# A change to a kernel

A Trainium2 kernel in raw Bass. Each change is traced through the code before it is run; then its result is given, and at the end why.

## The inputs

From the reference program:

~~~python
D_MODEL = 1024
BATCH = 1
SEQ = 512
DEPTH = 1
CTX_LEN = 256
GRID_W = 64
EPS = 1e-6
HEAD_DIM = 64
ROPE_THETA = 10000.0
ATT_HEADS = 8
ATT_KV_HEADS = 2
ATT_GROUP = ATT_HEADS // ATT_KV_HEADS
WINDOW = 128
ATT_BLOCK = 128
ATT_Q_W = ATT_HEADS * HEAD_DIM
ATT_KV_W = ATT_KV_HEADS * HEAD_DIM
SSM_HEADS = 8
SSM_HEAD_DIM = 64
SSM_INNER = SSM_HEADS * SSM_HEAD_DIM
SSM_GROUPS = 2
SSM_STATE = 64
SSM_CONV = 3
SSM_CHUNK = 128
SSM_BC_W = SSM_GROUPS * SSM_STATE
SSM_XBC_W = SSM_INNER + 2 * SSM_BC_W
DT_MIN = 0.001
DT_MAX = 0.1
FNET_GROUPS = 8
FNET_GROUP_DIM = 64
FNET_WIDTH = FNET_GROUPS * FNET_GROUP_DIM
SCONV_WIDTH = 512
SCONV_K = 3
N_BRANCHES = 4
BRANCH_W = 512
IN_SIZES = (ATT_Q_W, ATT_KV_W, ATT_KV_W, SSM_INNER, SSM_XBC_W, 2 * SSM_HEADS, FNET_WIDTH, 3 * SCONV_WIDTH)
IN_PROJ_W = sum(IN_SIZES)
N_EXPERTS = 32
N_EXPERT_GROUPS = 8
EXPERTS_PER_GROUP = N_EXPERTS // N_EXPERT_GROUPS
TOP_K = 2
D_EXPERT = 512
EXPERT_BLOCK = 128
~~~

The reference program's inputs, by name, type and shape:

~~~text
x: float32 [1, 512, 1024]
c: float32 [1, 1024]
ctx: float32 [1, 256, 1024]
c_ctx: float32 [1024]
norm1_w: float32 [1, 1024]
norm2_w: float32 [1, 1024]
w_ada: float32 [1, 1024, 6144]
b_ada: float32 [1, 6144]
w_in: float32 [1, 1024, 4112]
attn_sink: float32 [1, 8]
ssm_conv_w: float32 [1, 3, 768]
ssm_conv_b: float32 [1, 768]
ssm_dt_bias: float32 [1, 2, 8]
ssm_a_log: float32 [1, 2, 8]
ssm_d: float32 [1, 8]
ssm_norm_w: float32 [1, 512]
sconv_w: float32 [1, 3, 512]
w_gate: float32 [1, 1024, 4096]
b_gate: float32 [1, 4096]
w_branch: float32 [1, 4, 512, 1024]
w_o: float32 [1, 1024, 1024]
w_router: float32 [1024, 32]
router_bias: float32 [32]
moe_w1: float32 [1, 32, 1024, 512]
moe_w3: float32 [1, 32, 1024, 512]
moe_w2: float32 [1, 32, 512, 1024]
final_norm_w: float32 [1024]
~~~

## The kernel

This version passes the check below. Parts that the changes do not touch are left out, as marked.

~~~python
from contextlib import ExitStack
import numpy as np
import concourse.bass as bass
from concourse import mybir
F32 = mybir.dt.float32
FR = mybir.dt.float32r
I32 = mybir.dt.int32
U32 = mybir.dt.uint32
ALU = mybir.AluOpType
ACT = mybir.ActivationFunctionType
AX = mybir.AxisListType
P = 128
D, KD = 1024, 8
S, NCH = 512, 4
SC, NCC = 256, 2
EPS = 1e-6
NEG = -1.0e30
HD = 64
NE, NG, EPG = 32, 8, 4
BLK = 128
SLOTS = 3
MAXH = 2 * S // (BLK // 2 + 1)
MAXU = SLOTS * MAXH
UNIT = 4096
TILE = 1024
RING, HI_RING = 5, 3
ROUNDS = MAXU // SLOTS
HALF = BLK // 2
NTAB = 2 * (MAXU + 6)
UM = 3 * NTAB
UM_N = UM + 5
EARLY = 2
E0 = NE // 2
VD = P + 16
NCOS = S // 2 + 1
C_ID, C_LE, C_GE, C_LT, C_GT, C_ONE, C_PERM, C_BD, C_MASK = 0, 128, 256, 384, 512, 640, 768, 896, 1152
C_N = C_MASK + 7 * 128
Q_G1, Q_G2, Q_GF, Q_BADA, Q_BG, Q_CW, Q_CB, Q_SW, Q_SN, Q_C, Q_EPS, Q_EPS4, Q_ZERO, Q_IOTA, Q_DUMP, Q_DST = (
    0, 8, 16, 24, 72, 104, 122, 128, 140, 144, 160, 161, 162, 163, 164, 165)
Q_SUM = 173
Q_N = 175
R_DTB, R_ALOG, R_D, R_SINK, R_RB, R_IE, R_IG, R_IB, R_IH = 0, 16, 32, 40, 48, 80, 112, 120, 248
R_N = 376
MIX_ORDER = (3, 2, 0, 1)
def timeline():
# ... lines 46 to 48 left out
    def tile(*jobs):
        nonlocal t, macc
        t += [*jobs, ("macc", macc)]
        if macc > 4 and macc % 4 == 1:
            t += [("mod", macc // 4)]
        macc += 1
# ... lines 55 to 73 left out
    def attention():
        nonlocal att_step
        h, att_step = att_step, att_step + 1
        even = h % 2 == 0
        return ([("O", h // 2 - 2)] * (even and h >= 4) + [("T", h - 2)] * (2 <= h < 34) + [("S", h // 2)] * (even and h < 32))
# ... lines 79 to 86 left out
    def side():
        nonlocal point
        point += 1
        if point % 2 == 1 and att_step < 35:
            return attention()
        if ssm and (point % 2 == 0 or point % 4 == 3 or len(ssm) < 5):
            return [x for x in [ssm.pop(0)] if x]
        return []
    for i, n in enumerate(MIX_ORDER):
        if i == 3:
            t += [x for x in ssm if x]
            ssm = []
        for d in range(8):
            t += [("gate", n, d)] + side() + side() + [("proj", n, d)] + side() + side()
    for d in range(8):
        t += [("wo", d)] + ([("sw",)] if d == 4 else []) + ([("rtk", d - 2)] if d > 1 else [])
    t += [("rtk", 6), ("ssq2",), ("rtk", 7), ("rt",)] + [("h2tr", c) for c in range(NCH)] + [("g2",), ("cnt",), ("pick", 0), ("bexp",), ("pick", 1),
                                                                   ("up0",), ("tab",)]
    return t
def tile_of(s):
    k = s[0]
    if k in ("xbc", "xbcc"):
        return "xbc", s[1]
    if k in ("k", "kc"):
        return (k[0],)
    if k in ("fu", "q", "cg", "sx", "bg", "zk", "gate", "wo", "macc"):
        return s
    if k == "proj":
        return "branch", s[1], s[2] // 2
    return None
def is_split(x):
    return x[0] != "macc" and x[:2] != ("branch", MIX_ORDER[0])
def tile_order():
# ... lines 120 to 133 left out
        if x[0] != "macc":
            soonest = need[x] = min(need[x], soonest)
    return sorted(order, key=lambda x: need[x]), last
ROT3 = {"xbc", "xbcc", "k", "kc", "vc", "fu", "q", "rot", "cg", "sx", "bg", "wo"}
def bank_plan(steps):
    used, plan, rot = {}, {}, 0
    for s in steps:
        k = s[0]
        if k in ROT3:
            b = rot % 3
            rot += 1
        elif k in ("gate", "proj", "O"):
            b = ("gate", "proj", "O").index(k)
        elif k == "S":
            b = 3
        elif k == "sw":
            b = 3
        elif k == "h2tr":
            b = 3 + s[1] % 2 * 2
        elif k == "V":
            b = 5 - s[1] % 2 * 5
        elif k == "T":
            b = 5
        elif k == "F":
            b = 2 + s[1] % 2 * 5
        elif k in ("xtr", "btr", "ytr"):
            b = 3 + s[1] % 2 * 4
        elif k in ("G", "y") and s[1] >= 2:
            b = 3
        elif k == "seg" and s[1] >= 2 and s[3]:
            b = 5
        elif k == "ssq2" or s == ("mod", 0):
            b = 0
        elif k in ("ssq", "ssqc"):
            b = 3
        elif k in ("ynorm", "macc", "zk", "rtk", "dt", "csq"):
            continue
        elif k in ("mr", "v"):
# ... lines 172 to 187 left out
        plan[s] = (b, used[b])
# ... lines 189 to 192 left out
def head(h):
    blk, g, j = h // 8, h % 2, h // 2 % 4
    if blk == 0:
        return blk, g, j, [0, 1, 4, 5], 3 * P
    keys = [4, 5] + [c for c in (blk - 1, blk, blk + 1) if c < NCH]
    return blk, g, j, keys, 0
def hd_index(h):
    return h % 2 * 4 + h // 2 % 4
def sq_tile(d):
    return 0 if d == 0 else 3 if d == KD - 1 else 1 + d % 2
def chunk_cols(c):
    return c * P if c < NCH else S + 2 + (c - NCH) * P
class Tally:
    def __init__(self, eng):
        self.eng, self.count, self.last = eng, {}, None
    def __call__(self, sem, value=None):
        n = self.count.get(sem.name, 0) + 1 if value is None else value
        self.count[sem.name] = n
        self.last = (sem, n)
        return sem, 1
    def settle(self):
        if self.last:
            self.eng.wait_ge(*self.last)
            self.last = None
def build(nc, xT, ctxT, adaw, stream, consts, cossin, dft, cols, rows, wv, wrt, umap, wa, wb, w2, h2d, ybuf, gfin, out):
    ctx = ExitStack()
    BASE = 16512
    def at(name, off, shape, dt=F32):
        return nc.alloc_sbuf_tensor_at(name, shape, dt, offset=BASE + off)
# ... lines 222 to 242 left out
    V = at("V", 65536, [P, 2, NCH * 256])
    E = at("E", 65536, [P, 2, S])
# ... lines 245 to 261 left out
    WV = at("WV", 130240, [P, KD, VD])
# ... lines 263 to 274 left out
    H = at("H", 177344, [P, KD, S])
    CT = at("CT", 193728, [P, C_N])
    o = 193728 + C_N * 4
    def up(n):
        return (n + 31) // 32 * 32
    QC = at("QC", o, [P, Q_N]); o += up(Q_N * 4)
    RW = at("RW", o, [P, R_N]); o += up(R_N * 4)
# ... lines 282 to 296 left out
    PT = [at("PT0", 73728 + 7680, [P, 640]), at("PT1", o, [P, 640])]; gf_at.append(o); o += 2560
# ... lines 298 to 300 left out
    hA = at("hA", 131072, [P, KD, S])
    h2t = at("h2t", 114688, [P, NCH, D])
    m0 = SLOTS * 3 * UNIT * 4
# ... lines 304 to 307 left out
    WR = at("WR", m0, [P, KD, NE]); m0 += 1024
# ... lines 309 to 320 left out
    w32 = at("w32", m0, [P, NCH, NE]); m0 += 512
    w32b = at("w32b", m0, [P, NCH, NE]); m0 += 512
    g8 = at("g8", m0, [P, 6, NCH, 8]); m0 += 768
    sml = at("sml", m0, [P, 16, NCH]); m0 += 256
    cnt = at("cnt", m0, [P, 4, NE]); m0 += 512
    ucat = at("ucat", m0, [P, 4, 2 * NE]); m0 += 1024
    slotf = at("slotf", m0, [P, 2, NCH]); m0 += 32
    wts = at("wts", m0, [P, 2, NCH]); m0 += 32
    bex = at("bex", m0, [P, 2 * NE]); m0 += 256
    bec = at("bec", m0, [P, 2]); m0 += 32
    step = at("step", m0, [P, 2 * NE]); m0 += 256
    brow = at("brow", m0, [1, P], I32); m0 += 512
    nbk = at("nbk", m0, [1, 2], I32); m0 += 32
    sde = at("sde", m0, [P, 4]); sv = at("sv", m0 + 64, [P, NCH, EARLY]); m0 += 32
    sdt = at("sdt", m0 + 32, [P, NCH, EARLY]); m0 += 64
    bpf = at("bpf", m0, [P, 4, 8]); m0 += 128
    bpi = at("bpi", m0, [P, 2, 8], I32); m0 += 64
    tabd = at("tabd", m0, [P, NTAB], U32); m0 += up(NTAB * 4)
    tabt = at("tabt", m0, [P, NTAB], U32); m0 += up(NTAB * 4)
    idx = at("idx", m0, [P, 4], U32); m0 += 32
    xr = [at(f"xr{h}", m0 + 2048 * h, [P, S]) for h in range(2)]; m0 += 4096
    ohs = at("ohs", m0 - 4096, [P, NCH, EARLY * HALF])
    pa = at("pa", m0, [P, NCH + 1, NE])
    oneb = at("oneb", m0 + 4096, [P, 8, NTAB]); onep = at("onep", m0 + 4096 + up(8 * NTAB * 4), [P, 8, BLK])
    xs_ = [at(f"xs_{h}", m0 + 2048 + 2048 * h, [P, S]) for h in range(2)]
    ysb = [at(f"ysb{h}", m0 + 6144 + 2048 * h, [P, S]) for h in range(2)]
    sg = [at(f"sg{h}", m0 + 10240 * h, [P, S // 2]) for h in range(2)]
    at_ = [at(f"at_{h}", m0 + 1024 + 10240 * h, [P, S // 2]) for h in range(2)]; m0 += 12288
    assert m0 <= 177344, m0
    gat = at("gat", 0, [P, 2, NCH, D])
    fin = at("fin", 32768, [P, NCH, D])
    sq3 = at("sq3", 49152, [P, D])
    orow = at("orow", 53248, [P, NCH, D])
    rs3 = at("rs3", 69632, [P, 5, NCH])
    dgw = at("dgw", 69760, [P, 2, NCH, P])
    def weights_at(j, k):
        return ering[:, j, (0, 2, 1)[k] if j == SLOTS - 1 else k, :]
    psum = ctx.enter_context(nc.psum_tensor("psum", [P, 8, 512], F32))
    def bk(b, n=1):
        return psum[:, b:b + n, :].rearrange("p b n -> p (b n)")
    steps = timeline()
    plan = bank_plan(steps)
    full = [ctx.enter_context(nc.semaphore(f"bank_full{i}")) for i in range(8)]
    empty = [ctx.enter_context(nc.semaphore(f"bank_read{i}")) for i in range(8)]
    def sem(name):
        return ctx.enter_context(nc.semaphore(name))
# ... lines 367 to 373 left out
    x_again, wr_in, um_in = sem("x_again"), sem("wr_in"), sem("um_in")
# ... lines 375 to 391 left out
    w_in = [[sem(f"w_in{j}_{k}") for k in range(3)] for j in range(SLOTS)]
# ... lines 393 to 420 left out
    def branch_of(n):
        return {3: scT, 2: uT, 0: attT, 1: ssmT}[n]
    def branch_done(eng, n):
        job_read(eng, {3: ("bg", 3), 2: ("F", 3), 0: ("O", 15), 1: ("ytr", 3)}[n])
    def place(x):
        return ada_ring[:, raw_index[x] % 2, :] if x[0] == "macc" else ring[:, raw_index[x] % RING, :]
    def hi_place(x):
        return ring_hi[:, hi_slot[x], :]
    def lo_place(x):
        return ring_lo[:, raw_index[x] % RING, :]
    def arrived(eng, x):
        n = 2 if x[0] == "macc" else RING
        i = raw_index[x]
        eng.wait_ge((ada_tile if x[0] == "macc" else tile_in)[i % n], 16 * (i // n + 1))
    def released(eng, x):
        s = last_use[x]
        if s[0] == "macc":
            eng.wait_ge(macc_ready, s[1] + 1)
        elif s[0] == "zk" and s[1] < 3:
            eng.wait_ge(zk_done, s[1] + 1)
        else:
            job_full(eng, ("z", 3) if s[0] == "zk" else s)
    def job_full(eng, s):
        b, n = plan[s]
        eng.wait_ge(full[b], n)
    def job_read(eng, s):
        b, n = plan[s]
        eng.wait_ge(empty[b], n)
    def claim(eng, s):
        b, n = plan[s]
        if n > 1:
            eng.wait_ge(empty[b], n - 1)
        return b
# ... lines 454 to 459 left out
    def _(sp):
# ... lines 461 to 468 left out
        for i, x in enumerate(order):
# ... lines 470 to 478 left out
            sp.dma_start(place(x), stream[i]).then_inc((ada_tile if ada_side else tile_in)[j], 16)
            if x == ("wo", 2):
                job_full(sp, ("gate", MIX_ORDER[-1], 7))
                job_full(sp, ("proj", MIX_ORDER[-1], 7))
                sp.dma_start(WR[:, :, :], wrt).then_inc(wr_in, 16)
                sp.dma_start(um[:, :], umap).then_inc(um_in, 16)
                sp.dma_start(H[:, :, :], xT).then_inc(x_again, 16)
                sp.wait_ge(merge_done, 32)
                for q in range(2):
                    sp.dma_start(gfr[q][:, :], gfin[:, q * S:q * S + S]).then_inc(gf_in, 16)
            if x == ("xbc", 0):
                sp.dma_start(WV[:, :, :], wv).then_inc(wv_in, 16)
            if x == ("xbc", 1):
                sp.dma_start(hcx[:, :, :], ctxT).then_inc(c_in, 16)
                sp.dma_start(CT[:, :], consts).then_inc(const_in, 16)
            if x == ("xbc", 2):
                sp.dma_start(cs[:, :, :], cossin).then_inc(cs_in, 16)
            if x == ("fu", 2):
                job_full(sp, ("kc",))
                sp.dma_start(dftm[:, :, :], dft).then_inc(dft_in, 16)
        weights = (wa, wb, w2)
        def early(u, k):
            sp.dma_start(weights_at(u, k), weights[k][E0 + u]).then_inc(w_in[u][k], 16)
        def chosen(j, k, e):
            sp.dma_start(weights_at(j, k), weights[k][bass.ds(e, 1), :, :].rearrange("a p n -> (a p) n")
                         ).then_inc(w_in[j][k], 16)
        sp.wait_ge(merge_done, 32)
        early(0, 2)
        early(1, 1)
        early(1, 2)
        job_full(sp, ("wo", KD - 1))
        early(0, 0)
        early(0, 1)
        early(1, 0)
        for c in range(NCH):
            job_read(sp, ("h2tr", c))
            sp.dma_start(h2d[c * P:(c + 1) * P, :], h2t[:, c, :]).then_inc(h2_out, 16)
        job_full(sp, ("bexp",))
        sp.wait_ge(route_done, 1)
        job_full(sp, ("g2",))
        e = sp.value_load(brow[0:1, EARLY:EARLY + 1], min_val=0, max_val=NE - 1)
# ... lines 520 to 550 left out
    def _(pe):
        def mm(out, lhsT, rhs, start, stop):
            return nc.tensor.matmul(out, lhsT, rhs, start=start, stop=stop)
        ID = CT[:, C_ID:C_ID + P]
        def three(out, w_hi, w_lo, h_hi, h_lo, start, stop):
            mm(out, w_hi, h_hi, start, False)
            mm(out, w_hi, h_lo, False, False)
            return mm(out, w_lo, h_hi, False, stop)
        XT, HB, AT, YB = [bk(0), bk(1)], [bk(2), bk(3)], [bk(4), bk(5)], [bk(6), bk(7)]
        def tokens_in(h, count):
            pe.wait_ge(xr_in[h], 16 * count)
            for q in range(4):
                ins = nc.tensor.transpose(XT[h][:, q * P:q * P + P], xr[h][:, q * P:q * P + P], ID)
            ins.then_inc(xt_full[h], 1)
        def up_and_gate(h, j, count, arrived_at, frees=False):
            pe.wait_ge(xs_ready[h], count)
            for k in range(KD):
                if k % 4 == 0:
                    pe.wait_ge(w_in[j][k // 4], arrived_at)
                o = k % 4 * P + k // 4 * HALF
                for c in range(2):
                    w = (k % 4 * 2 + c) * S
                    ins = mm(HB[h][c * HALF:c * HALF + HALF, :], xs_[h][:, o:o + HALF], weights_at(j, k // 4)[:, w:w + S],
                             k == 0, k == KD - 1)
                    if frees and k + c == 0:
                        ins.then_inc(w13_free, 1)
            ins.then_inc(h_full[h], 1)
        def act_turn(h, count):
            pe.wait_ge(act_ready[h], count)
            for q in range(2):
                ins = nc.tensor.transpose(AT[h][:, q * P:q * P + P], sg[h][:, q * P:q * P + P], ID)
            ins.then_inc(at_full[h], 1)
        def down(h, j, count, arrived_at):
            pe.wait_ge(at_ready[h], count)
            pe.wait_ge(y_read[h], count)
            pe.wait_ge(w_in[j][2], arrived_at)
            for f in range(4):
                o = f % 2 * P + f // 2 * HALF
                for c in range(2):
                    w = f * D + c * S
                    ins = mm(YB[h][c * HALF:c * HALF + HALF, :], at_[h][:, o:o + HALF], weights_at(j, 2)[:, w:w + S],
                             f == 0, f == 3)
            ins.then_inc(y_full[h], 1)
        def keep_warm(count):
            for _ in range(count):
                mm(bk(2)[:, 0:P], one_t[:, :], one_t[:, :], True, True)
        def spare(count):
            for _ in range(count):
                mm(bk(2), ID, CT[:, 0:S], True, True)
        def to_columns(u):
            job_read(pe, ("mr", u))
            for j in range(4):
                o = (4 * u + j) * 2
                ins = mm(bk(0)[:, o:o + 2], modrow[:, u, j * P:j * P + P], QC[:, Q_SUM:Q_SUM + 2], True, True)
            return ins
        def split_there(x):
            pe.wait_ge(hi_ready, split_index[x] + 1)
            pe.wait_ge(lo_ready, split_index[x] + 1)
        def project(s, cols, x, ctx_side):
            b = claim(pe, s)
            hi, lo = hi_place(x), lo_place(x)
            h_hi, h_lo = (hchi, hclo) if ctx_side else (Hhi, Hlo)
            for k in range(KD):
                ins = three(bk(b)[:, 0:cols], hi[:, k * P:k * P + P], lo[:, k * P:k * P + P], h_hi[:, k, :], h_lo[:, k, :],
                            k == 0, k == KD - 1)
            return ins.then_inc(full[b], 1)
        for s in steps:
# ... lines 618 to 705 left out
            elif k0 == "rot":
                b = claim(pe, s)
                job_read(pe, ("k",) if s[1] == 0 else ("q", s[1] - 1))
                mm(bk(b), CT[:, C_PERM:C_PERM + P], ropet[:, s[1] % 2, :], True, True).then_inc(full[b], 1)
            elif k0 == "dec":
                b = claim(pe, s)
# ... lines 712 to 763 left out
            elif k0 == "G":
# ... lines 765 to 767 left out
                mm(bk(b)[:, 0:P], xbcT[g * 64:g * 64 + 64, 4, o:o + P], xbcT[g * 64:g * 64 + 64, 5, o:o + P],
                   True, True).then_inc(full[b], 1)
            elif k0 == "seg":
                c, g, d = s[1:]
                b = claim(pe, s)
                pe.wait_ge(am_ready, 2 * (2 * c + g) + d + 1)
                m = C_GT if d == 0 else C_LT
                mm(bk(b), CT[:, m:m + P], Am[:, d, :], True, True).then_inc(full[b], 1)
            elif k0 == "yoff":
                c, g = s[1:]
# ... lines 778 to 878 left out
                ins.then_inc(full[b], 1)
            elif k0 == "ssq2":
                b = claim(pe, s)
                pe.wait_ge(sum2_ready, 1)
                pe.wait_ge(sq7_ready, 1)
                for c in range(NCH):
                    for q in (0, KD - 1):
                        ins = mm(bk(b)[:, 2 * c:2 * c + 2], sqs[:, sq_tile(q), c * P:c * P + P], CT[:, C_ONE:C_ONE + 2], q == 0, q > 0)
                ins.then_inc(full[b], 1)
            elif k0 == "sw":
                b = claim(pe, s)
                pe.wait_ge(swk_ready, 1)
                mm(bk(b)[:, 0:NE], CT[:, C_ONE:C_ONE + P], swr[:, :], True, True).then_inc(full[b], 1)
            elif k0 == "rtk":
                k = s[1]
                b = claim(pe, ("rt",)) if k == 0 else plan[("rt",)][0]
                if k == 0:
                    pe.wait_ge(wr_in, 16)
                pe.wait_ge(ha_ready, k + 1)
                for c in range(NCH):
                    ins = mm(bk(4 + c)[:, 0:NE], hA[:, k, c * P:c * P + P], WR[:, k, :], k == 0, k == KD - 1)
                if k == KD - 1:
                    ins.then_inc(full[b], 1)
            elif k0 == "h2tr":
                b = claim(pe, s)
                c = s[1]
                if c == 0:
                    job_read(pe, ("rt",))
                for k in range(KD):
                    ins = nc.tensor.transpose(bk(b, 2)[:, k * P:k * P + P], hA[:, k, c * P:c * P + P], ID)
                ins.then_inc(full[b], 1)
            elif k0 == "g2":
                b = claim(pe, s)
                pe.wait_ge(dg_ready, 1)
                for q in range(2):
                    ins = mm(bk(b)[q * HALF:q * HALF + HALF, :], CT[:, C_ONE:C_ONE + HALF], dg[:, q * S:q * S + S], True, True)
                ins.then_inc(full[b], 1)
            elif k0 == "cnt":
                b = claim(pe, s)
                pe.wait_ge(asg_ready, 1)
                ones = CT[:, C_ONE:C_ONE + P]
                rank = bk(b)[:, NE:NE + NCH * NE]
                mm(rank, CT[:, C_LT:C_LT + P], asg[:, :, :].rearrange("p c n -> p (c n)"), True, False)
                pe.wait_ge(pa_ready, 1)
                mm(rank, ones, pa[:, 0:NCH, :].rearrange("p c n -> p (c n)"), False, True)
                mm(bk(b)[:, 0:NE], ones, pa[:, NCH, :], True, True).then_inc(full[b], 1)
            elif k0 == "pick":
                b = claim(pe, s)
                pe.wait_ge(ohs_ready, 1)
                for k in range(4):
                    if s[1] == 0 and k == 3:
                        b5 = claim(pe, ("bexp",))
                        pe.wait_ge(bex_ready, 1)
                        mm(bk(b5)[0:1, 0:MAXU + 3], bec[:, 0:1], ID[:, 0:MAXU + 3], True, True).then_inc(full[b5], 1)
                    o = (s[1] * 4 + k) * P
                    for c in range(NCH):
# ... lines 935 to 983 left out
        for c in range(NCH):
            pe.wait_ge(gat_in[c], 16)
            mm(bk(c), dgw[:, 0, c, :], gat[:, 0, c, S:D], True, False)
            for k in range(4):
                mm(bk(c)[:, k * P:k * P + P], H[:, 4 + k, c * P:c * P + P], ID, False, False)
            mm(bk(c), dgw[:, 1, c, :], gat[:, 1, c, S:D], False, True).then_inc(fin2_ready, 1)
    @block.scalar
    def _(act):
        t = Tally(act)
        def A(out, in_, f, **kw):
            return nc.scalar.activation(out, in_, f, **kw)
# ... lines 995 to 997 left out
        def split_hi(i):
            x = split_tiles[i]
            arrived(act, x)
            if hi_before[x]:
                released(act, hi_before[x])
            A(hi_place(x), place(x), ACT.Copy).then_inc(*t(hi_ready))
            t.settle()
        for s in steps:
# ... lines 1006 to 1009 left out
            if k0 in ("ssq", "ssqc"):
# ... lines 1011 to 1014 left out
                if k0 == "ssqc":
# ... lines 1016 to 1019 left out
                    for k in range(NCH):
                        A(hchi[:, 2 * k:2 * k + 2, :], hcx[:, 2 * k:2 * k + 2, :], ACT.Copy).then_inc(*t(hhi_ready))
            elif k0 == "mr":
                b, _n = plan[s]
# ... lines 1024 to 1028 left out
                job_full(act, s)
                A(modrow[:, s[1], :], bk(b), ACT.Copy).then_inc(*t(empty[b], plan[s][1]))
                if s[1] == 3:
                    split_hi(0)
            elif s == ("mod", 0):
                def whole(k):
                    act.wait_ge(hlo_ready, k + 1)
                    A(Hx[:, k, :], Hx[:, k, :], ACT.Identity, bias=mods[:, k, 0:1]).then_inc(*t(h_ready))
# ... lines 1037 to 1047 left out
            elif k0 in ("xbc", "xbcc"):
# ... lines 1049 to 1055 left out
                if k0 == "xbc":
                    A(pads[:, m % 2, 1:1 + S], bk(b), ACT.Copy).then_inc(*t(empty[b], plan[s][1]))
                else:
                    A(pads[:, m % 2, S + 3:S + 3 + SC], bk(b)[:, 0:SC], ACT.Copy).then_inc(*t(empty[b], plan[s][1]))
                    for mm_ in ([m - 1] if m else []) + ([m] if m == 5 else []):
                        act.wait_ge(conv_done, mm_ + 1)
# ... lines 1062 to 1064 left out
            elif k0 in ("k", "q"):
# ... lines 1066 to 1068 left out
                if i >= 2:
                    act.wait_ge(rope_ready, i - 1)
                A(ropet[:, i % 2, :], bk(b), ACT.Copy).then_inc(*t(empty[b], plan[s][1]))
            elif k0 in ("v", "vc"):
                b, _n = plan[s]
                job_full(act, s)
                c, n = (s[1], 1) if k0 == "v" else (NCH, NCC)
                x = bk(b)[:, 0:n * VD].rearrange("p (c n) -> p c n", n=VD)
                A(dts[:, 0, c * 16:(c + n) * 16].rearrange("p (c n) -> p c n", n=16), x[:, :, P:VD], ACT.Copy).then_inc(*t(act_c))
                t.settle()
                A(vt[:, c:c + n, :], x[:, :, 0:P], ACT.Copy).then_inc(*t(empty[b], plan[s][1]))
            elif k0 in ("kc", "fu"):
                b, _n = plan[s]
                job_full(act, s)
                out = kcT[:, :] if k0 == "kc" else uT[:, s[1], :]
                n = SC if k0 == "kc" else S
                A(out, bk(b)[:, 0:n], ACT.Copy).then_inc(*t(empty[b], plan[s][1]))
            elif k0 == "dt":
                act.wait_ge(dt_abs, 1)
# ... lines 1088 to 1092 left out
            elif k0 == "cg":
# ... lines 1094 to 1098 left out
                else:
                    job_read(act, ("sx", m - 1))
                A(th[:, 0, 0:S], bk(b), ACT.Copy).then_inc(*t(empty[b], plan[s][1]))
            elif k0 == "z":
                c = s[1]
# ... lines 1104 to 1110 left out
            elif k0 in ("xtr", "btr"):
                b, _n = plan[s]
                job_full(act, s)
                if k0 == "xtr":
                    A(xs[:, s[1], :], bk(b), ACT.Copy).then_inc(*t(empty[b], plan[s][1]))
                else:
                    A(btm[:, 3 * s[1]:3 * s[1] + 3, :].rearrange("p a n -> p (a n)"), bk(b)[:, 0:384],
                      ACT.Copy).then_inc(*t(empty[b], plan[s][1]))
            elif k0 == "V":
                ft = s[1]
# ... lines 1121 to 1124 left out
                if ft >= 2:
                    job_full(act, ("F", ft - 2))
                A(V[:, ft % 2, :], bk(b, 2), ACT.Copy).then_inc(*t(empty[b], plan[s][1]))
            elif k0 == "F":
                b, _n = plan[s]
                job_full(act, s)
                if s[1] >= 2:
                    job_read(act, ("F", s[1] - 2))
                A(fodd[:, s[1] % 2, 0:S - NCOS], bk(b)[:, NCOS:S], ACT.Copy).then_inc(*t(fodd_ready))
            elif k0 == "S":
                for h in (2 * s[1], 2 * s[1] + 1):
                    t.settle()
                    W = len(head(h)[3]) * P
# ... lines 1138 to 1142 left out
            elif k0 == "T":
                h = s[1]
                b, _n = plan[s]
                W = len(head(h)[3]) * P
# ... lines 1147 to 1149 left out
                else:
                    job_full(act, ("O", h // 2 - 1))
                A(PT[h % 2][:, 0:W], bk(b, 2)[:, 0:W], ACT.Copy).then_inc(*t(empty[b], plan[s][1]))
            elif k0 == "seg":
                c, g, d = s[1:]
# ... lines 1155 to 1168 left out
            elif k0 == "gate":
                n, d = s[1:]
                b, _n = plan[s]
                if d == 0 and n != MIX_ORDER[0]:
                    branch_done(act, n)
                    job_full(act, ("proj", MIX_ORDER[MIX_ORDER.index(n) - 1], KD - 1))
                    for k in range(4):
                        A(bhi[:, k, :], branch_of(n)[:, k, :], ACT.Copy).then_inc(*t(bhi_ready))
                    t.settle()
                job_full(act, s)
# ... lines 1179 to 1185 left out
            elif k0 == "proj" and s[1] == MIX_ORDER[-1]:
                k = s[2]
                act.wait_ge(merge_done, 3 * KD + k + 1)
                A(mhi[:, k, :], merged[:, k, :], ACT.Copy).then_inc(*t(mhi_ready))
            elif k0 == "wo":
                d = s[1]
                job_read(act, s)
                if d < KD - 1:
                    A(sqs[:, sq_tile(d), :], H[:, d, :], ACT.Square).then_inc(*t(sq2_ready))
                A(hA[:, d, :], H[:, d, :], ACT.Copy, scale=A1[:, d, 1:2]).then_inc(*t(ha_ready))
                if d == KD - 2:
                    A(sqw[:, :], QC[:, Q_EPS:Q_EPS + 1], ACT.Sqrt).then_inc(*t(act_c))
            elif k0 == "ssq2":
                b, _n = plan[s]
                job_full(act, s)
                A(rst[:, 0, :], bk(b)[:, 0:8].rearrange("p (c t) -> p c t", t=2)[:, :, 0], ACT.Sqrt, scale=1.0 / D,
                  bias=QC[:, Q_EPS:Q_EPS + 1]).then_inc(*t(empty[b], plan[s][1]))
            elif k0 == "h2tr":
                b, _n = plan[s]
                job_full(act, s)
                act.wait_ge(rst_ready, 1)
                A(h2t[:, s[1], :], bk(b, 2), ACT.Copy, scale=rst[:, 1, s[1]:s[1] + 1]).then_inc(*t(empty[b], plan[s][1]))
            elif k0 == "g2":
                b, _n = plan[s]
                job_full(act, s)
                A(G2[:, :], bk(b), ACT.Copy).then_inc(*t(empty[b], plan[s][1]))
            elif k0 == "rt":
                A(sqw[:, :], QC[:, Q_EPS:Q_EPS + 1], ACT.Sigmoid).then_inc(*t(act_c))
                act.wait_ge(lg_ready, 1)
                A(lg[:, :, :], lg[:, :, :], ACT.Sigmoid).then_inc(*t(rexp))
            elif k0 == "tab":
                act.wait_ge(oneb_ready, 1)
                for i in range(8):
                    A(oneb[:, i, :], oneb[:, i, :], ACT.Copy, scale=QC[:, Q_DST + i:Q_DST + i + 1]).then_inc(*t(tab_ready))
        HB, AT, YB = [bk(2), bk(3)], [bk(4), bk(5)], [bk(6), bk(7)]
        def sigma(h, count):
            act.wait_ge(h_full[h], count)
            A(sg[h][:, :], HB[h][:, 0:S // 2], ACT.Sigmoid).then_inc(sig_ready[h], 1)
        def act_columns(h, count):
            act.wait_ge(at_full[h], count)
            A(at_[h][:, :], AT[h][:, 0:S // 2], ACT.Copy).then_inc(at_ready[h], 1)
        sigma(0, 1)
        act.wait_ge(route_done, 3)
# ... lines 1229 to 1243 left out
        for c in range(NCH):
            act.wait_ge(xrow_full, c + 1)
            A(Xr[:, 0:4, c, :], bk(4 + c % 2).rearrange("p (k n) -> p k n", k=4), ACT.Copy).then_inc(xrow_ready, 1)
        A(sqw[:, :], QC[:, Q_EPS:Q_EPS + 1], ACT.Sqrt).then_inc(*t(act_c))
        for c in range(NCH):
# ... lines 1249 to 1258 left out
    def _(v):
        t = Tally(v)
        V_ = nc.vector
        def link(ins):
            ins.then_inc(*t(dve_c))
            t.settle()
        def TT(out, a, b, op):
            return V_.tensor_tensor(out, a, b, op)
# ... lines 1267 to 1275 left out
        def merge_lo(k):
            v.wait_ge(mhi_ready, k + 1)
            TT(mlo[:, k, :], merged[:, k, :], mhi[:, k, :].bitcast(F32), ALU.subtract).then_inc(*t(mlo_ready))
        def split_lo(i):
            x = split_tiles[i]
            v.wait_ge(hi_ready, i + 1)
            TT(lo_place(x), place(x), hi_place(x).bitcast(F32), ALU.subtract).then_inc(*t(lo_ready))
            t.settle()
        def conv(x, w, a, n):
            link(V_.scalar_tensor_tensor(a, x[:, 1:1 + n], w[1], a, ALU.mult, ALU.add))
            return V_.scalar_tensor_tensor(a, x[:, 2:2 + n], w[2], a, ALU.mult, ALU.add)
        def xbc_finish(m):
            v.wait_ge(tanh_done, m + 1)
            V_.scalar_tensor_tensor(xbcT[:, m, :], th[:, m % 2, 0:770], 1.0, acc[:, m % 2, 0:770], ALU.add,
                                    ALU.mult).then_inc(*t(xbc_ready))
        def norm_probs(h):
            W = len(head(h)[3]) * P
            v.wait_ge(exp_done, 2 * h + 2)
            link(TT(amx[:, h, 4:5], amx[:, h, 2:3], amx[:, h, 3:4], ALU.add))
            link(V_.reciprocal(amx[:, h, 5:6], amx[:, h, 4:5]))
            V_.tensor_scalar(sc[:, h % 3, 0:W], sc[:, h % 3, 0:W], amx[:, h, 5:6], None, ALU.mult).then_inc(*t(prob_ready))
        XT, HB, YB = [bk(0), bk(1)], [bk(2), bk(3)], [bk(6), bk(7)]
        def token_columns(h, count):
            v.wait_ge(xt_full[h], count)
            TT(xs_[h][:, :].rearrange("p (q a n) -> p q a n", q=4, a=2), XT[h].rearrange("p (q a n) -> p q a n", q=4, a=2),
               mods[:, 24:32, 0].rearrange("p (a q) -> p q a", q=4).unsqueeze(3).to_broadcast([P, 4, 2, HALF]),
               ALU.add).then_inc(xs_ready[h], 1)
        def first_tokens(s_):
            TT(xs_[0][:, :].rearrange("p (q a n) -> p q a n", q=4, a=2),
               bk(0, 2).rearrange("p (a q m) -> p q a m", a=2, q=4)[:, :, :, s_ * HALF:s_ * HALF + HALF],
               mods[:, 24:32, 0].rearrange("p (a q) -> p q a", q=4).unsqueeze(3).to_broadcast([P, 4, 2, HALF]),
               ALU.add).then_inc(xs_ready[0], 1)
        def silu_times(h, count):
            v.wait_ge(sig_ready[h], count)
            TT(sg[h][:, :], sg[h][:, :], HB[h][:, 0:S // 2], ALU.mult).then_inc(a1_done[h], 1)
            v.wait_ge(a1_done[h], count)
            TT(sg[h][:, :], sg[h][:, :], HB[h][:, S // 2:S], ALU.mult).then_inc(act_ready[h], 1)
        def rows_out(h, count, full_at):
            v.wait_ge(y_full[h], full_at)
            v.wait_ge(y_out[h], 16 * count)
            TT(ysb[h][:, :], YB[h], G2[:, :], ALU.mult).then_inc(y_read[h], 1)
        def hb(ap, n):
            return ap.unsqueeze(2).to_broadcast([P, ap.shape[1], n])
        def sum_squares(first, last):
            v.wait_ge(sq_ready, first + 1)
            for k in range(first + 1, last):
                v.wait_ge(sq_ready, k + 1)
                ins = TT(sq[:, first, :], sq[:, first, :], sq[:, k, :], ALU.add)
                if k < last - 1:
                    link(ins)
            ins.then_inc(*t(sum_ready))
            t.settle()
        sum_squares(0, KD)
        for s in steps:
# ... lines 1330 to 1361 left out
                def scaled(k):
                    V_.scalar_tensor_tensor(Hx[:, k, :], Hx[:, k, :], A1[:, k, 0:1], rsx[:, :], ALU.mult,
                                            ALU.mult).then_inc(*t(hm_ready))
# ... lines 1365 to 1405 left out
            elif k0 == "dt":
# ... lines 1407 to 1409 left out
                T_ = [dts[:, i, :] for i in range(8)]
# ... lines 1411 to 1471 left out
            elif k0 == "S":
                p = s[1]
                keys, mo = head(2 * p)[3:]
                W = len(keys) * P
# ... lines 1476 to 1520 left out
            elif k0 == "G":
# ... lines 1522 to 1524 left out
                else:
                    TT(Gm[:, 0, :], bk(b)[:, 0:P], CT[:, C_LE:C_LE + P], ALU.mult).then_inc(*t(gm_ready))
                TT(Gm[:, 1, :], bk(b)[:, 0:P], CT[:, C_GE:C_GE + P], ALU.mult).then_inc(*t(empty[b], plan[s][1]))
            elif k0 == "seg":
                c, g, d = s[1:]
# ... lines 1530 to 1578 left out
                else:
                    job_read(v, s)
                    TT(merged[:, d, :], merged[:, d, :], mtmp[:, :], ALU.add).then_inc(*t(merge_done))
                if n == MIX_ORDER[-1] and d:
                    merge_lo(d - 1)
            elif k0 == "wo":
                d = s[1]
                if d == 0:
                    link(V_.tensor_scalar(A1[:, :, 0], mods[:, 16:24, 0], 0.5, None, ALU.mult))
                    merge_lo(KD - 1)
                    link(V_.scalar_tensor_tensor(A1[:, :, 1], mods[:, 32:40, 0], 1.0, QC[:, Q_G2:Q_G2 + 8], ALU.add,
                                                 ALU.mult))
                    v.wait_ge(x_again, 16)
                if d == 1:
                    v.wait_ge(wr_in, 16)
                    link(V_.memset(pa[:, 0, :], 0.0))
                    link(V_.memset(pa[:, 0, E0:E0 + EARLY], -float(HALF) / P))
                    link(V_.memset(ucat[:, 3, :], 0.0))
                    link(V_.memset(step[:, :], 1.0))
                    link(V_.memset(step[:, NE - 1:NE], 1.0 - NE))
                    link(V_.memset(step[:, 2 * NE - 1:2 * NE], 1.0 - NE))
                    link(V_.memset(ucat[:, 3, NE:NE + 1], float(EARLY)))
                    TT(dg[:, :].rearrange("p (k n) -> p k n", k=KD), CT[:, C_ID:C_ID + P].unsqueeze(1).to_broadcast([P, KD, P]),
                       hb(mods[:, 40:48, 0], P), ALU.mult).then_inc(*t(dg_ready))
                    link(TT(swk[:, :, :], WR[:, :, :], hb(mods[:, 24:32, 0], NE), ALU.mult))
                    V_.tensor_reduce(swr[:, :], swk[:, :, :].rearrange("p k n -> p n k"), AX.X, ALU.add).then_inc(*t(swk_ready))
                    t.settle()
                if d > 1:
                    v.wait_ge(sq2_ready, d)
                    ins = TT(sqs[:, 0, :], sqs[:, 0, :], sqs[:, sq_tile(d - 1), :], ALU.add)
                    ins.then_inc(*t(sum2_ready if d == KD - 1 else dve_c))
# ... lines 1610 to 1613 left out
                if d == KD - 1:
                    job_read(v, s)
                    TT(sqs[:, sq_tile(d), :], H[:, d, :], H[:, d, :], ALU.mult).then_inc(*t(sq7_ready))
            elif k0 == "rt":
                job_full(v, s)
                TT(lg[:, :, :], psum[:, 4:8, 0:NE], hb(rst[:, 1, :], NE), ALU.mult).then_inc(*t(empty[b], plan[s][1]))
# ... lines 1620 to 1631 left out
                def first_max(out, x, iota, tmp, sm):
                    n = x.shape[2]
                    link(V_.tensor_reduce(sm, x, AX.X, ALU.max))
                    link(TT(tmp, x, sm.unsqueeze(2).to_broadcast([P, NCH, n]), ALU.is_equal))
                    link(V_.scalar_tensor_tensor(tmp, tmp, -1000.0, iota.unsqueeze(1).to_broadcast([P, NCH, n]),
                                                 ALU.mult, ALU.add))
                    link(V_.tensor_reduce(sm, tmp, AX.X, ALU.min))
                    link(TT(out, tmp, sm.unsqueeze(2).to_broadcast([P, NCH, n]), ALU.is_equal))
                first_max(g8[:, 3], g8[:, 0], RW[:, R_IG:R_IG + 8], g8[:, 1], sml[:, 0])
                def in_group(x):
                    return x.unsqueeze(3).to_broadcast([P, NCH, NG, EPG])
                def member(x):
                    return x.unsqueeze(2).to_broadcast([P, NCH, NG, EPG])
                def by_group(x):
                    return x.rearrange("p c (g t) -> p c g t", t=EPG)
# ... lines 1647 to 1658 left out
            elif k0 == "cnt":
# ... lines 1660 to 1680 left out
                link(V_.scalar_tensor_tensor(bex[:, :], ucat[:, 1, :], ru[:, 0:1], step[:, :], ALU.is_le, ALU.mult))
                V_.tensor_reduce(bec[:, 0:1], bex[:, :], AX.X, ALU.add).then_inc(*t(bex_ready))
                link(TT(ucat[:, 2, :], ucat[:, 1, :], ucat[:, 0, :], ALU.subtract))
                hs, ls = ucat[:, 2, 0:NE], ucat[:, 2, NE:2 * NE]
                link(TT(C[:, 2, :], ls, hs, ALU.subtract))
                link(TT(C[:, 2, :], C[:, 2, :], hv, ALU.subtract))
                def each(x):
                    return x.unsqueeze(1).to_broadcast([P, NCH, NE])
# ... lines 1689 to 1705 left out
                def over_experts(x):
                    link(TT(both[:, :, :, :], oh[:, :, :, :], x.unsqueeze(1).to_broadcast([P, 2, NCH, NE]), ALU.mult))
                    return both[:, :, :, :].rearrange("p k c n -> p (k c) n")
# ... lines 1709 to 1723 left out
                TT(oneb[:, :, :], vrow[:, 0].unsqueeze(1).to_broadcast([P, 8, NTAB]),
                   hb(bpf[:, 1], NTAB), ALU.is_equal).then_inc(*t(oneb_ready))
                link(V_.tensor_reduce(wts[:, :, :].rearrange("p k c -> p (k c)"), over_experts(lg[:, :, :]), AX.X, ALU.add))
                link(TT(sml[:, 2], wts[:, 0, :], wts[:, 1, :], ALU.add))
# ... lines 1728 to 1762 left out
        def rows_sum(c):
            v.wait_ge(gat_in[c], 16)
            v.wait_ge(xrow_ready, c + 1)
            f = fin[:, c, 0:S].rearrange("p (k n) -> p k n", k=4)
            link(V_.scalar_tensor_tensor(f, gat[:, 0, c, 0:S].rearrange("p (k n) -> p k n", k=4), wts[:, 0, c:c + 1],
                                         Xr[:, 0:4, c, :], ALU.mult, ALU.add))
            V_.scalar_tensor_tensor(fin[:, c, 0:S], gat[:, 1, c, 0:S], wts[:, 1, c:c + 1], fin[:, c, 0:S], ALU.mult,
                                    ALU.add).then_inc(fin_ready, 1)
        def rows_norm(c):
            v.wait_ge(std3, c + 1)
            if c == 0:
                v.wait_ge(gf_in, 32)
            link(V_.reciprocal(rs3[:, 2, c:c + 1], rs3[:, 1, c:c + 1]))
            for q in range(2):
                o = slice(q * S, q * S + S)
                ins = V_.scalar_tensor_tensor(orow[:, c, o], bk(c) if q else fin[:, c, o], rs3[:, 2, c:c + 1], gfr[q][:, :], ALU.mult, ALU.mult)
                ins.then_inc(*t(out_ready))
# ... lines 1780 to 1788 left out
    def _(g_):
        t = Tally(g_)
        G_ = nc.gpsimd
        def hb(ap, n):
            return ap.unsqueeze(2).to_broadcast([P, ap.shape[1], n])
# ... lines 1794 to 1834 left out
        def gather_at(h, at_rows):
            g_.sem_inc(idx_used, 1)
            G_.indirect_dma_start(out=xr[h][:, :], out_offset=None, in_=token_half,
                                  in_offset=bass.IndirectOffsetOnAxis(ap=at_rows, axis=0),
                                  bounds_check=2 * S - 1, oob_is_err=False).then_inc(xr_in[h], 16)
        def gather(h, col, count):
            G_.tensor_copy(idx[:, h:h + 1], tabt[:, col]).then_inc(idx_ready[h], 1)
            g_.wait_ge(idx_ready[h], count - 1)
            gather_at(h, idx[:, h:h + 1])
        def scatter(h, rows_):
            g_.sem_inc(idx_used, 1)
            G_.indirect_dma_start(out=row_half, in_=rows_[:, :], in_offset=None,
                                  out_offset=bass.IndirectOffsetOnAxis(ap=idx[:, 2 + h:3 + h], axis=0),
                                  bounds_check=4 * S - 1, oob_is_err=False).then_inc(y_out[h], 16)
        def rows_home_at(h, col, count):
            g_.wait_ge(y_out[h], 16 * count - 16)
            G_.tensor_copy(idx[:, 2 + h:3 + h], tabd[:, col]).then_inc(idx_ready[2 + h], 1)
            g_.wait_ge(idx_ready[2 + h], count)
            g_.wait_ge(y_read[h], count)
            scatter(h, ysb[h])
# ... lines 1855 to 1915 left out
def kernel(**inputs):
# ... lines 1917 to 1921 left out
    def chan(x, n):
        return x.reshape(n, P, -1).transpose(1, 0, 2)
    xT = chan(a["x"][0].T, KD)
    ctxT = chan(a["ctx"][0].T, KD)
    w_in = a["w_in"][0]
# ... lines 1927 to 1930 left out
    wo, wg = a["w_o"][0], a["w_gate"][0]
    def units(w):
        n = w.shape[1] // S
        return w.reshape(KD, P, n, S).transpose(2, 1, 0, 3).reshape(n, P, UNIT)
# ... lines 1935 to 1950 left out
        elif kind in ("bg", "cg", "sx"):
# ... lines 1952 to 1956 left out
    def col(x):
        return x.reshape(-1, P).T
# ... lines 1959 to 1973 left out
        _np.zeros((P, 1), _np.float32), _np.arange(P, dtype=_np.float32)[:, None],
# ... lines 1975 to 1985 left out
    ins = {"xT": xT, "ctxT": ctxT, "adaw": ada[:4], "stream": stream, "consts": consts, "cossin": cossin, "dft": dft, "cols": cols,
           "rows": rows, "wv": _np.concatenate([chan(v, KD), chan(dt, KD)], axis=2), "wrt": chan(a["w_router"], KD), "umap": umap, "wa": w13[:, 0], "wb": w13[:, 1], "w2": w2,
           "gfin": _np.broadcast_to(a["final_norm_w"][None, :], (P, D))}
    ins = {"in_" + k: _np.ascontiguousarray(v) for k, v in ins.items()}
    nc = _bacc.Bacc("TRN2", target_bir_lowering=False, num_devices=1)
    aps = {k[3:]: nc.dram_tensor(k, list(v.shape), _mybir.dt.from_np(v.dtype), kind="ExternalInput").ap()
           for k, v in ins.items()}
    aps["ybuf"] = nc.dram_tensor("expert_rows", [2 * S, D], _mybir.dt.float32, kind="Internal").ap()
    aps["h2d"] = nc.dram_tensor("token_rows", [S, D], _mybir.dt.float32, kind="Internal").ap()
    aps["out"] = nc.dram_tensor("out", [S, D], _mybir.dt.float32, kind="ExternalOutput").ap()
# ... lines 1996 to 1999 left out
~~~

## The check

Each version is built for the chip and then run in the instruction-level simulator with its race detector on. The run must end, and the outputs must be finite and agree with the reference within bounds. A version can fail by a data race, a semaphore race, a deadlock, NaN or inf, wrong values, a read of memory that it has not written, or a refusal by the build. The simulator fills memory that was never written with NaN and refuses most reads of bytes that still belong to an earlier tile.

## Change 1, to the kernel above

~~~diff
--- before.py
+++ after.py
@@ -498,10 +498,21 @@
                 sp.dma_start(dftm[:, :, :], dft).then_inc(dft_in, 16)
         weights = (wa, wb, w2)
         def early(u, k):
-            sp.dma_start(weights_at(u, k), weights[k][E0 + u]).then_inc(w_in[u][k], 16)
+            if k < 2:
+                sp.dma_start(weights_at(u, k), weights[k][E0 + u]).then_inc(w_in[u][k], 16)
+            else:
+                for q in range(2):
+                    o = slice(q * 2 * D, q * 2 * D + 2 * D)
+                    sp.dma_start(weights_at(u, k)[:, o], weights[k][E0 + u][:, o]).then_inc(w_in[u][k], 16)
         def chosen(j, k, e):
-            sp.dma_start(weights_at(j, k), weights[k][bass.ds(e, 1), :, :].rearrange("a p n -> (a p) n")
-                         ).then_inc(w_in[j][k], 16)
+            if k < 2:
+                sp.dma_start(weights_at(j, k), weights[k][bass.ds(e, 1), :, :].rearrange("a p n -> (a p) n")
+                             ).then_inc(w_in[j][k], 16)
+            else:
+                for q in range(2):
+                    o = slice(q * 2 * D, q * 2 * D + 2 * D)
+                    sp.dma_start(weights_at(j, k)[:, o], weights[k][bass.ds(e, 1), :, o].rearrange("a p n -> (a p) n")
+                                 ).then_inc(w_in[j][k], 16)
         sp.wait_ge(merge_done, 32)
         early(0, 2)
         early(1, 1)
@@ -583,8 +594,9 @@
         def down(h, j, count, arrived_at):
             pe.wait_ge(at_ready[h], count)
             pe.wait_ge(y_read[h], count)
-            pe.wait_ge(w_in[j][2], arrived_at)
             for f in range(4):
+                if f % 2 == 0:
+                    pe.wait_ge(w_in[j][2], arrived_at * 2 + (f // 2 * 16 - 16))
                 o = f % 2 * P + f // 2 * HALF
                 for c in range(2):
                     w = f * D + c * S
~~~

### Trace

1. The hunks in order.
   - `early(u, k)`: for `k < 2` the single transfer stays. For `k == 2` two DMAs from the SP queue write column slices of `weights_at(u, 2)`, each with `.then_inc(w_in[u][2], 16)`.
   - `chosen(j, k, e)`: the same split for an expert picked at run time. Two DMAs write slot `j`, both incrementing `w_in[j][2]`.
   - `down`: the single wait before the `f` loop goes. In its place, at `f == 0` and `f == 2`, stands `pe.wait_ge(w_in[j][2], arrived_at * 2 + (f // 2 * 16 - 16))`.
   - Touched: the third weight buffer of each slot in `ering`, the semaphores `w_in[j][2]`, and PE reads feeding `YB[h]`, which is banks 6 or 7.

2. Slices. `D` is 1024, so `q = 0` gives columns 0 to 2047 and `q = 1` gives 2048 to 4095. `UNIT` is 4096, so together they cover the row once, with no overlap. `weights[k][E0 + u][:, o]` and `weights_at(u, k)[:, o]` are both [128, 2048]. In `chosen`, `weights[k][bass.ds(e, 1), :, o]` is [1, 128, 2048] and the rearrange gives [128, 2048]. The shapes agree, dim 0 still walks the partitions and the last dim is contiguous. The operands are legal for an HWDGE copy with no cast.

3. Does the slot order matter? `weights_at(j, k)` uses `(0, 2, 1)[k]` for the last slot and `k` otherwise. The slice is taken after that choice, on the writer's side and on the reader's side through the same function. For `j = 2, k = 2` both reach row 1 of the slot. The placement is consistent.

4. Which half does each `f` read? `w = f * D + c * S`, width 512.
   - `f = 0`: columns 0 to 1023.
   - `f = 1`: columns 1024 to 2047.
   - `f = 2`: columns 2048 to 3071.
   - `f = 3`: columns 3072 to 4095.
   
   So `f = 0, 1` need the first DMA and `f = 2, 3` need the second. The wait at `f == 2` also covers `f == 3`, since PE issues it earlier in its own stream.

5. Do the values add up? A first fill of a slot has `arrived_at = 16`, by the old scheme of one 16 per fill. At `f = 0` the wait is 32 + (0 - 16) = 16; at `f = 2` it is 32 + (16 - 16) = 32. Two DMAs add 32, so the second is reachable. A second fill, with 32, waits for 48 and then 64, against a running total of 64. A middle fill `r` waits for `32r - 16` and `32r`. The last fill has the same form. The calls that pass `arrived_at` are left out; on any multiple of 16 that counted fills before, the doubled totals match. No deadlock shows here. Whether another wait on `w_in[j][2]` exists among the left-out lines cannot be read.

6. Does the `up_and_gate` side change? It waits `w_in[j][k // 4]` for `k = 0` and `k = 4`, that is indices 0 and 1. Those still receive one increment of 16 per fill, because `k < 2` keeps the old branch. This side is untouched.

7. Does the wait for 16 at `f == 0` name the first DMA? In `early(0, 2)` the loop runs `q = 0` and then `q = 1`:
   - `sp.dma_start(weights_at(u, k)[:, o], ...).then_inc(w_in[u][k], 16)`, columns 0 to 2047
   - the same line again, columns 2048 to 4095
   
   No SP wait stands between the two. Both are in flight on the same semaphore at once. The Trainium skill, page "DMA: Bandwidth & Descriptors", states that a DMA's 16 is made of separate increments by up to 16 engines that finish independently. With 128 partitions as the outer dim, `k` is 16 engines per transfer, each adding 1.

8. Follow a schedule. Suppose engines 0 to 14 have finished the first transfer and engine 15 has not, and engine 0 has already gone on to finish its share of the second. The semaphore holds 15 + 1 = 16. `pe.wait_ge(w_in[0][2], 16)` passes. Unless another wait covers the first transfer, the `f = 0` matmuls would then read columns 0 to 1023 on all 128 partitions, while engine 15's partitions of the first half have not landed. The same page describes this case: two DMAs in flight on one semaphore let a wait for 16 pass before the earlier has fully landed, with stale partitions seen on trn2.

9. Does the shared SP queue order them? The same page says that completion is not FIFO per issuing engine. Within one SDMA engine the strongly ordered increment follows that engine's earlier writes, but nothing orders one engine against another. Queue order therefore does not close the question.

10. Could some other wait in `down` imply that the first DMA is complete? The neighbours are `pe.wait_ge(at_ready[h], count)`, raised by ACT's copy of the transposed activations, and `pe.wait_ge(y_read[h], count)`, raised by the vector engine. Their producers hang on `h_full`, so on `w_in[j][0]` and `w_in[j][1]`, which belong to other DMAs. None waits on `w_in[j][2]`. In the early loads, `early(0, 0)` and `early(0, 1)` are issued after `early(0, 2)`. Much time may pass before unit 0's `down`, yet elapsed time is not an order.

11. Is the wait at `f == 2` sound? It needs the full 32, and only these two DMAs raise the semaphore in that fill, so both have landed by then. The fault lies only in the intermediate value. `chosen` repeats it in slot `j`: two back-to-back DMAs, one semaphore, an intermediate wait.

12. Comparison with the printed multi-DMA semaphores: `gf_in` takes two loads and its reader waits `v.wait_ge(gf_in, 32)`, the full total, so either order of increments satisfies it. The changed `down` is different in kind, since it waits for part of a total fed by two unordered transfers.

13. Weighing. Slices, coverage, operands and totals hold, so neither a build refusal nor a hang is forecast. The fault is structural: where no earlier wait covers the fill, the wait for `arrived_at * 2 - 16` can be met by increments of either DMA. An unordered read of the first half follows from that same wait, but the ambiguous wait itself comes first. Wrong numbers would need an unlucky completion order and rank below. The forecast is that the race detector reports a semaphore race on `w_in[j][2]` at the first `down`.

Verdict before the run: it fails with a semaphore race (chance of passing: 12 in 100).

### Result

The version failed with a semaphore race.

~~~text
SemaphoreRace: PE (I-4885) waits for semaphore $218 w_in0_2 >= 304, which can be met by SP (I-543) (incremented it to 304) and also by SP (I-548) (incremented it to 320): on hardware the wait may pass after either.
~~~

## Trying a fix

Steps 7 and 8 found this fault. In the message PE I-4885 waits for w_in0_2 >= 304 (32 * 10 - 16), which SP I-543 (to 304) or I-548 (to 320) can meet. Second halves need another semaphore per slot: early single-use ones serve, since the allocation has no three left.

~~~diff
--- before.py
+++ after.py
@@ -419,4 +419,5 @@
             assert when_ < spots[x_][0]
             split_at.setdefault(steps[when_], []).append(i_)
+    w2_rest = (wv_in, cs_in, dft_in)
     def branch_of(n):
         return {3: scT, 2: uT, 0: attT, 1: ssmT}[n]
@@ -504,5 +505,5 @@
                 for q in range(2):
                     o = slice(q * 2 * D, q * 2 * D + 2 * D)
-                    sp.dma_start(weights_at(u, k)[:, o], weights[k][E0 + u][:, o]).then_inc(w_in[u][k], 16)
+                    sp.dma_start(weights_at(u, k)[:, o], weights[k][E0 + u][:, o]).then_inc(w2_rest[u] if q else w_in[u][k], 16)
         def chosen(j, k, e):
             if k < 2:
@@ -513,5 +514,5 @@
                     o = slice(q * 2 * D, q * 2 * D + 2 * D)
                     sp.dma_start(weights_at(j, k)[:, o], weights[k][bass.ds(e, 1), :, o].rearrange("a p n -> (a p) n")
-                                 ).then_inc(w_in[j][k], 16)
+                                 ).then_inc(w2_rest[j] if q else w_in[j][k], 16)
         sp.wait_ge(merge_done, 32)
         early(0, 2)
@@ -597,5 +598,5 @@
             for f in range(4):
                 if f % 2 == 0:
-                    pe.wait_ge(w_in[j][2], arrived_at * 2 + (f // 2 * 16 - 16))
+                    pe.wait_ge(w2_rest[j] if f else w_in[j][2], arrived_at + (16 if f else 0))
                 o = f % 2 * P + f // 2 * HALF
                 for c in range(2):
~~~

Each half now has its own counter. wv_in, cs_in and dft_in each stand at 16 from one printed load, so the second wait adds 16 to arrived_at. Their new increments follow merge_done 32, likely reached only after those loads were consumed, so older waits for 16 stay unambiguous. No semaphore is added. The risk is a left-out further increment of one of the three, or a left-out refill order that no longer covers both halves. Chance of passing: 82 in 100.

The patched version passed the check.

The run confirms that the patched version passes the check; it was not run on a chip. The patch cures the fault: each half has its own count and the split stays. It gives up dedicated semaphores. That "the allocation has no three left" rests on no printed line, and that older users of `wv_in`, `cs_in` and `dft_in` finish before `merge_done` 32 was a guess at left-out lines.

## Why change 1 failed

The deciding rule is that of the Trainium skill, page "DMA: Bandwidth & Descriptors": a transfer over 16 engines raises its semaphore in 16 independent steps, so with two unordered transfers in flight on one semaphore a count short of their full total does not say which data has landed. Before the change one DMA filled the whole block and `down` waited for its full count. A chip would likely be harmed: the page reports stale partitions measured on trn2 in this pattern. This kernel on a chip: not run.

The trace in hindsight. The forecast was right, and steps 7 and 8 decided it. Step 13 is false in "at the first `down`": the wait named is that of the tenth fill, and the message does not say why earlier fills go unnamed. Step 10 is false in "Their producers hang on `h_full`" and "None waits on `w_in[j][2]`": past its first count `y_read` comes from `rows_out`, which waits `y_full`, raised by an earlier `down` that waits on `w_in[j][2]` of its own slot. That earlier wait covers no later fill, so for the wait named in the message its conclusion stands. Step 5 rested on unprinted `arrived_at` values; 304 fits its `32r - 16` with r = 10. The early read that step 13 ranks second goes with the same repair, since in the patched version the wait before `f == 0` takes the full count of the first half's own semaphore.

To carry over. When one DMA is split in two on a shared semaphore and the consumer waits for the first half's count, check whether anything orders the two transfers; by the DMA skill page, issue order on one queue does not, and on that semaphore only the full total says that both have landed. A semaphore for each half keeps the early start.
